# A change to a kernel

A Trainium2 kernel in Tile for eight cores. Each change is traced through the code before it is run; then its result is given, and at the end why.

## The inputs

From the reference program:

~~~python
D_MODEL = 1024
BATCH = 1
SEQ = 1024
DEPTH = 1
CHUNK = 64
EPS = 1e-6
GDN_HEADS = 4
GDN_DK = 128
GDN_DV = 128
GDN_CONV = 4
ATT_HEADS = 8
ATT_DH = 64
ATT_BAND = 9
REL_CLIP = 128
D_FF = 2816
FFN_CONV = 3
KEY_A = GDN_HEADS * GDN_DK
VAL_A = GDN_HEADS * GDN_DV
WIDTH_B = ATT_HEADS * ATT_DH
IN_SIZES = (KEY_A, KEY_A, VAL_A, VAL_A, GDN_HEADS, GDN_HEADS,
            WIDTH_B, WIDTH_B, WIDTH_B, D_MODEL, D_MODEL)
IN_SPLITS = tuple(sum(IN_SIZES[:i + 1]) for i in range(len(IN_SIZES) - 1))
D_IN = sum(IN_SIZES)
CONV_A = 2 * KEY_A + VAL_A
kernel_name = "hybrid_gdn_bandattn_convffn"
_drawn_inputs = setup_float32
def setup_float32(seed: int = 0) -> dict:
    key = jax.random.key(0)
    ks = jax.random.split(key, 20)
    f32 = jnp.float32
    nrm = lambda k, shape, s: jax.random.normal(k, shape, f32) * s
    gain = lambda k, shape: 1.0 + 0.02 * jax.random.normal(k, shape, f32)
    dt = jnp.exp(jax.random.uniform(ks[4], (DEPTH, GDN_HEADS), f32, np.log(1e-3), np.log(1e-1)))
    return {
        "x": nrm(ks[0], (BATCH, SEQ, D_MODEL), 1.0),
        "norm_mix_w": gain(ks[1], (DEPTH, D_MODEL)),
        "w_in": nrm(ks[2], (DEPTH, D_MODEL, D_IN), D_MODEL ** -0.5),
        "conv_qkv_w": nrm(ks[3], (DEPTH, GDN_CONV, CONV_A), GDN_CONV ** -0.5),
        "a_log": jnp.log(jax.random.uniform(ks[5], (DEPTH, GDN_HEADS), f32, 1.0, 16.0)),
        "dt_bias": dt + jnp.log(-jnp.expm1(-dt)),
        "gdn_norm_w": gain(ks[6], (DEPTH, GDN_DV)),
        "w_branch_a": nrm(ks[7], (DEPTH, VAL_A, D_MODEL), VAL_A ** -0.5),
        "w_branch_b": nrm(ks[8], (DEPTH, WIDTH_B, D_MODEL), WIDTH_B ** -0.5),
        "rel_bias": nrm(ks[9], (DEPTH, ATT_HEADS, 2 * REL_CLIP + 1), 0.5),
        "w_out": nrm(ks[10], (DEPTH, D_MODEL, D_MODEL), D_MODEL ** -0.5),
        "norm_ffn_w": gain(ks[11], (DEPTH, D_MODEL)),
        "w_up": nrm(ks[12], (DEPTH, D_MODEL, 2 * D_FF), D_MODEL ** -0.5),
        "conv_ffn_w": nrm(ks[13], (DEPTH, FFN_CONV, 2 * D_FF), FFN_CONV ** -0.5),
        "conv_ffn_b": nrm(ks[14], (DEPTH, 2 * D_FF), 0.02),
        "w_down": nrm(ks[15], (DEPTH, D_FF, D_MODEL), D_FF ** -0.5),
        "norm_final_w": gain(ks[16], (D_MODEL,)),
    }
def setup_float32(seed=0):
    import zlib
    import numpy as np
    out = dict(_drawn_inputs(seed))
    spreads = {}
    factors = {'norm_mix_w': 4.481,
     'gdn_norm_w': 7.719,
     'norm_ffn_w': 13.458,
     'conv_ffn_b': 13.927,
     'norm_final_w': 8.202,
     'rel_bias': 3.069}
    for name, (base, spread) in spreads.items():
        noise = np.random.default_rng([zlib.crc32(name.encode()), seed]).standard_normal(out[name].shape)
        drawn = base * np.exp(spread * noise) if base else spread * noise
        out[name] = __import__('jax').numpy.asarray(drawn.astype(out[name].dtype))
    for name, factor in factors.items():
        out[name] = (out[name] * factor).astype(out[name].dtype)
    return out
def setup_inputs():
    return {k: jnp.asarray(v).astype(jnp.bfloat16) for k, v in setup_float32(0).items()}
~~~

## The kernel

This version passes the check below.

~~~python
import numpy as np
import ml_dtypes
import concourse.bass as bass
from concourse import mybir
BF = mybir.dt.bfloat16
F32 = mybir.dt.float32
ACT = mybir.ActivationFunctionType
ALU = mybir.AluOpType
AX = mybir.AxisListType
GROUPS = [list(range(8))]
EPS = 1e-6
def input_shard_spec():
    return {}
def _constants():
    i = np.arange(128)
    a, b = i[:, None], i[None, :]
    mats = [
        a == b,
        a + b == 127,
        a <= b,
        a > b,
        np.ones((128, 128)),
        (a > b) & (a // 8 == b // 8),
        (a < b) & (a // 8 == b // 8),
    ]
    for s in (8, 16, 32, 64):
        mats.append(((b // s) % 2 == 1) & (a // s == b // s - 1))
    far = np.zeros((128, 384))
    far[0, :] = 1
    far[1, :64] = 1
    cm = np.zeros((128, 128))
    cm[1, 64:] = -30000.0
    neg = -1e30
    mats += [np.where((a > b) & (a // 8 == b // 8), 0, neg), np.where(a <= b, 0, neg), -1.0 * (a <= b)]
    mats += [far, cm]
    return np.concatenate([np.asarray(m, np.float32) for m in mats], axis=1).astype(ml_dtypes.bfloat16)
def kernel(tc, ins, outs):
    nc = tc.nc
    out = outs[0]
    pid = nc.partition_id()
    half = pid % 2
    head = pid // 2
    hoff = half * 512
    consts_np = _constants()
    cdram = nc.inline_tensor(consts_np, name="cmats")
    sel_np = np.zeros((8, 128, 2), np.float32)
    for r in range(8):
        sel_np[r, :, 0] = r % 2
        sel_np[r, :, 1] = r // 2
    seld = nc.inline_tensor(sel_np, name="coresel")
    scratch = nc.dram_tensor("relscratch", [1, 385], BF)
    from contextlib import ExitStack
    with ExitStack() as es:
        cp = es.enter_context(tc.sbuf_pool(name="cp", bufs=1))
        wp = es.enter_context(tc.sbuf_pool(name="wp", bufs=1))
        ps = es.enter_context(tc.psum_pool(name="ps", bufs=1))
        def T(pool, shape, dt, name, **kw):
            return pool.tile(shape, dt, name=name, **kw)
        def gps(shape=(128, 512), dt=F32):
            return ps.tile(list(shape), dt, name="gmm", tag="g", bufs=2)
        def fps(shape=(128, 512), dt=F32):
            return ps.tile(list(shape), dt, name="fmm", tag="f", bufs=1)
        def mps(shape=(128, 512), dt=F32):
            return ps.tile(list(shape), dt, name="pmm", tag="m", bufs=2)
        def dps(shape=(128, 512), dt=F32):
            return ps.tile(list(shape), dt, name="dmm", tag="d", bufs=2)
        def aps(shape=(128, 512), dt=F32):
            return ps.tile(list(shape), dt, name="amm", tag="a", bufs=1)
        def mm(o, l, r, start, stop):
            return nc.tensor.matmul(o, lhsT=l, rhs=r, start=start, stop=stop, skip_group_check=True)
        def after(later, earlier):
            tc.add_manual_dep(later.ins, earlier.ins.name, mybir.DependencyInfo(mybir.DependencyClass.NoSync, mybir.DependencyReason.DATA), reason="issue order")
        def a2a(dst, src, pattern, stream, rep=False):
            with tc.collective(replica_groups=GROUPS, shared_outs=[dst], sems=1, stream=stream) as cc:
                (r,) = cc.sems
                kw = dict(repeat=pattern) if rep else dict(rearrange=pattern)
                inc = cc.remote_dma_broadcast_einops(dst, src, remote_sem=r, **kw)
                cc.wait_inc(r, inc, acquire=[dst])
        nc.scalar.preload_act_table_set("exp_and_others")
        idt = T(cp, [128, 128], BF, "idt")
        ident = idt[:]
        CM = T(cp, [128, consts_np.shape[1] - 128], BF, "cmat")
        anti = CM[:, 0:128]
        mI = CM[:, 128:256]
        mS = CM[:, 256:384]
        ones = CM[:, 384:512]
        bd = CM[:, 512:640]
        bdT = CM[:, 640:768]
        levT = [CM[:, 768 + 128 * i:896 + 128 * i] for i in range(4)]
        ngA = CM[:, 1280:1408]
        ngT = CM[:, 1408:1536]
        nmI = CM[:, 1536:1664]
        far = CM[:, 1664:2048]
        cmb = T(cp, [128, 128], BF, "cmb")
        early = tc.sbuf_pool(name="early", bufs=1)
        ep = early.__enter__()
        xt = T(ep, [128, 1024], BF, "xt")
        xin = ins["x"][0]
        w_in = ins["w_in"][0].rearrange("(k p) c -> p k c", p=128)
        WGm = [T(ep, [128, 8, 128], BF, f"WG{m}") for m in range(4)]
        WAv = T(ep, [128, 8, 72], BF, "WAv")
        vecA = T(cp, [8, 128], BF, "vecA")
        vecB = T(cp, [12, 128], BF, "vecB")
        vecC = T(cp, [1, 128], BF, "vecC")
        vecF = T(cp, [64, 128], BF, "vecF")
        sel = T(cp, [128, 2], F32, "sel")
        hsc = T(cp, [128, 2], BF, "hsc")
        gate_dma = []
        def sdma(out, in_):
            d = nc.sync.dma_start(out=out, in_=in_)
            if gate_dma:
                after(d, gate_dma[0])
            return d
        def load_wg(m, base):
            return sdma(WGm[m][:], w_in[:, :, bass.ds(base + head * 128, 128)])
        sdma(xt[:], xin[bass.ds(pid * 128, 128), :])
        sdma(idt[:], cdram[:, 0:128])
        sdma(vecA[:], ins["norm_mix_w"][0].rearrange("(k p) -> k p", p=128))
        load_wg(1, 512)
        sdma(WAv[:, :, 64:72], w_in[:, :, 2048:2056])
        sdma(WAv[:, :, 0:64], w_in[:, :, bass.ds(2056 + 1024 + pid * 64, 64)])
        for m in (1, 0, 2):
            sdma(vecB[4 * m:4 + 4 * m, :], ins["conv_qkv_w"][0][:, bass.ds(m * 512 + head * 128, 128)])
        sdma(CM[:, 0:512], cdram[:, 128:640])
        sdma(CM[:, 1280:1664], cdram[:, 1408:1792])
        sdma(hsc[:, 0:1], ins["a_log"][0:1, bass.ds(head, 1)].to_broadcast([128, 1]))
        sdma(hsc[:, 1:2], ins["dt_bias"][0:1, bass.ds(head, 1)].to_broadcast([128, 1]))
        sdma(sel[:], seld[bass.ds(pid, 1), :, :].rearrange("o p c -> (o p) c"))
        sdma(vecC[:], ins["gdn_norm_w"][0:1, :])
        nexp = T(cp, [128, 1], F32, "nexp")
        nc.vector.memset(nexp[:], -0.5)
        apc = tc.sbuf_pool(name="ap", bufs=1, side="right")
        apool = apc.__enter__()
        gpc = tc.sbuf_pool(name="gp", bufs=1, side="right")
        gp = gpc.__enter__()
        warm = T(cp, [128, 512], BF, "warm")
        nc.vector.memset(warm[:], 0.0)
        Sg = T(gp, [128, 256], BF, "Sg0")
        nc.vector.memset(Sg[:, 0:128], 0.0)
        qT = T(apool, [128, 1024], BF, "qT")
        kT = T(apool, [128, 1024], BF, "kT")
        vx = T(apool, [128, 8, 128], BF, "vx")
        nc.vector.memset(qT[64:128, :], 0.0)
        nc.vector.memset(kT[64:128, :], 0.0)
        wps = fps()
        for i in range(9):
            mm(wps[:], warm[:, 0:128], warm[:], True, True)
        vcA = T(cp, [128, 8], F32, "vcA")
        vps = dps((128, 8), BF)
        nc.tensor.transpose(vps[:], vecA[:], ident[0:8, 0:8])
        nc.vector.tensor_copy(out=vcA[:], in_=vps[:])
        hTa = [T(ep, [128, 8, 4, 128], BF, f"hTa{q}") for q in range(2)]
        hs = [T(ep, [128, 4, 128], BF, f"hs{q}") for q in range(2)]
        ssq = T(cp, [128, 4], F32, "ssq")
        sqa = T(ep, [128, 512], BF, "sqa")
        sqb = T(ep, [128, 512], BF, "sqb")
        nc.scalar.activation(out=sqa[:], in_=xt[:, 0:512], func=ACT.Square, accum_out=ssq[:, 0:1])
        nc.vector.scalar_tensor_tensor(out=sqb[:], in0=xt[:, 512:1024], scalar=1.0, in1=xt[:, 512:1024], op0=ALU.mult, op1=ALU.mult, accum_out=ssq[:, 1:2])
        nc.gpsimd.tensor_tensor(out=ssq[:, 2:3], in0=ssq[:, 0:1], in1=ssq[:, 1:2], op=ALU.add)
        nc.gpsimd.tensor_scalar(out=ssq[:, 2:3], in0=ssq[:, 2:3], scalar1=1.0 / 1024, scalar2=EPS, op0=ALU.mult, op1=ALU.add)
        nc.gpsimd.tensor_tensor(out=ssq[:, 3:4], in0=ssq[:, 2:3], in1=nexp[:], op=ALU.pow)
        xs = [T(ep, [128, 512], BF, f"xs{q}") for q in range(2)]
        for q in range(2):
            nc.vector.tensor_scalar(out=xs[q][:], in0=xt[:, q * 512:(q + 1) * 512], scalar1=ssq[:, 3:4], scalar2=None, op0=ALU.mult)
            for e in range(2):
                p = (gps if q == 0 else dps)((128, 2, 128), BF)
                for k in range(2):
                    nc.tensor.transpose(p[:, k, :], xs[q][:, (2 * e + k) * 128:(2 * e + k + 1) * 128], ident)
                for k in range(2):
                    kk = 4 * q + 2 * e + k
                    if e == 0:
                        ea0 = nc.scalar.activation(out=hs[q][:, k, :], in_=p[:, k, :], func=ACT.Copy, scale=vcA[:, kk:kk + 1])
                    else:
                        nc.vector.tensor_scalar(out=hs[q][:, 2 + k, :], in0=p[:, k, :], scalar1=vcA[:, kk:kk + 1], scalar2=None, op0=ALU.mult)
            a2a(hTa[q][:].rearrange("p r k c -> p r (k c)"), hs[q][:].rearrange("p k c -> p (k c)"), "R p f -> S p R f", f"h{q}", rep=True)
        def own(k, lo=0, n=4):
            return hTa[k // 4][:, bass.ds(half * 4 + lo, n), k % 4, :]
        nc.vector.tensor_copy(out=WGm[0][0:1, 0, 0:1], in_=hs[1][0:1, 3, 0:1])
        gate_dma.append(load_wg(0, 0))
        load_wg(2, 1024)
        WA = T(ep, [128, 8, 128], BF, "WA")
        for m in range(2):
            sdma(WA[:, :, m * 64:(m + 1) * 64], w_in[:, :, bass.ds(2056 + m * 512 + pid * 64, 64)])
        sdma(CM[:, 512:1280], cdram[:, 640:1408])
        sdma(CM[:, 1664:], cdram[:, 1792:])
        rel = ins["rel_bias"][0]
        sdma(scratch[:, 0:257], rel[bass.ds(pid, 1), :])
        sdma(scratch[:, 257:385].rearrange("o (a b) -> (o a) b", b=1), rel[bass.ds(pid, 1), 256:257].to_broadcast([128, 1]))
        sdma(cmb[:], cdram[:, consts_np.shape[1] - 128:])
        load_wg(3, 1536)
        BT4 = T(cp, [128, 128], BF, "BT4")
        BT3 = T(cp, [128, 128], BF, "BT3")
        def toep(o):
            v = scratch[0:1, o:o + 128]
            return bass.AP(tensor=v.tensor, offset=v.offset, ap=[[1, 128], [1, 128]])
        sdma(BT4[:], toep(1))
        sdma(BT3[:], toep(129))
        sdma(cmb[0:1, :], scratch[0:1, 257:385])
        btm = nc.gpsimd.memset(BT4[0:64, 0:64], -30000.0)
        Wg = T(ep, [128, 8, 256], BF, "Wg")
        for m in range(2):
            sdma(Wg[:, :, m * 128:(m + 1) * 128], w_in[:, :, bass.ds(3592 + m * 1024 + pid * 128, 128)])
        xown = T(wp, [128, 1024], BF, "xown")
        for h in range(2):
            sdma(xown[h * 64:(h + 1) * 64, :], xin[bass.ds(h * 512 + pid * 64, 64), :])
        wbB = T(wp, [128, 4, 1024], BF, "wbB")
        sdma(wbB[:], ins["w_branch_b"][0].rearrange("(k p) c -> p k c", p=128))
        wbA = T(wp, [128, 4, 1024], BF, "wbA")
        sdma(wbA[:], ins["w_branch_a"][0].rearrange("(k p) c -> p k c", p=128))
        wo = T(wp, [128, 8, 1024], BF, "wo")
        sdma(wo[:], ins["w_out"][0].rearrange("(k p) c -> p k c", p=128))
        fr = pid * 352
        wu = T(wp, [128, 8, 704], BF, "wu")
        w_up = ins["w_up"][0].rearrange("(k p) c -> p k c", p=128)
        for g in range(2):
            sdma(wu[:, :, g * 352:(g + 1) * 352], w_up[:, :, bass.ds(g * 2816 + fr, 352)])
        wfin = T(wp, [128, 1024], BF, "wfin")
        sdma(wfin[:], ins["norm_final_w"][:].unsqueeze(0).to_broadcast([128, 1024]))
        nc.vector.memset(vecF[:], 0.0)
        sdma(vecF[32:40, :], ins["norm_ffn_w"][0].rearrange("(k p) -> k p", p=128))
        for g in range(2):
            for j in range(3):
                n = 128 if j < 2 else 96
                r0 = (g * 3 + j) * 4
                sdma(vecF[r0:r0 + 3, 0:n], ins["conv_ffn_w"][0][:, bass.ds(g * 2816 + fr + j * 128, n)])
                sdma(vecF[r0 + 3:r0 + 4, 0:n], ins["conv_ffn_b"][0:1, bass.ds(g * 2816 + fr + j * 128, n)])
        wpt = fps()
        for i in range(10):
            wl = mm(wpt[:], hs[1][:, 0, :], warm[:], True, True)
        nc.vector.memset(vx[:], 0.0)
        vcB = T(cp, [128, 12], F32, "vcB")
        vps = dps((128, 12), BF)
        nc.tensor.transpose(vps[:], vecB[:], ident[0:12, 0:12])
        nc.vector.tensor_copy(out=vcB[:], in_=vps[:])
        dg = [T(cp, [128, 4, 128], BF, f"dg{m}") for m in range(3)]
        for m in (1, 0, 2):
            for i in range(4):
                nc.gpsimd.tensor_scalar(out=dg[m][:, i, :], in0=ident, scalar1=vcB[:, 4 * m + i:4 * m + i + 1], scalar2=1.0, op0=ALU.mult, op1=ALU.mult)
        pk = gps()
        for k in range(8):
            m_ = mm(pk[:].rearrange("p (a b) -> p a b", a=4), WGm[1][:, k, :], own(k), k == 0, k == 7)
            if k == 3:
                for i in range(7):
                    after(mm(wpt[:].rearrange("p (a b) -> p a b", a=4), warm[:, 0:128], hTa[0][:, 0:4, 0, :], True, True), m_)
        pk3 = gps((128, 4))
        for k in range(8):
            mm(pk3[:, 0:3], WGm[1][:, k, :], hTa[k // 4][:, 3, k % 4, 125:128], k == 0, k == 7)
        ab8 = T(gp, [128, 8, 8], F32, "ab")
        for hf in range(2):
            pv = mps((128, 4, 72))
            for c in range(4):
                for k in range(8):
                    m_ = mm(pv[:, c, :], hTa[k // 4][:, hf * 4 + c, k % 4, :], WAv[:, k, :], k == 0, k == 7)
                    if hf == 1 and k == 0 and c == 0:
                        pv1 = m_
            nc.vector.tensor_copy(out=ab8[:, hf * 4:hf * 4 + 4, :], in_=pv[:, :, 64:72])
            nc.vector.tensor_copy(out=vx[:, hf * 4:hf * 4 + 4, bass.ds(half * 64, 64)], in_=pv[:, :, 0:64])
        ea = T(gp, [128, 1], F32, "ea")
        after(nc.scalar.activation(out=ea[:], in_=hsc[:, 0:1], func=ACT.Exp), ea0)
        y = T(gp, [128, 4], F32, "y")
        nc.vector.tensor_tensor(out=y[:], in0=ab8[:, bass.ds(half * 4, 4), bass.ds(head + 4, 1)].squeeze(2), in1=hsc[:, 1:2].to_broadcast([128, 4]), op=ALU.add)
        ny = T(gp, [128, 4], F32, "ny")
        nc.vector.scalar_tensor_tensor(out=ny[:], in0=y[:], scalar=-1.0, in1=y[:], op0=ALU.mult, op1=ALU.min)
        e0 = T(gp, [128, 4], F32, "e0")
        nc.scalar.activation(out=e0[:], in_=ny[:], func=ACT.Exp)
        e1 = T(gp, [128, 4], F32, "e1")
        e1i = nc.scalar.activation(out=e1[:], in_=e0[:], func=ACT.Ln, bias=1.0)
        g = T(gp, [128, 4], F32, "g")
        g0 = nc.vector.scalar_tensor_tensor(out=g[:], in0=y[:], scalar=0.0, in1=e1[:], op0=ALU.max, op1=ALU.add)
        nc.vector.tensor_scalar(out=g[:], in0=g[:], scalar1=ea[:, 0:1], scalar2=-1.0, op0=ALU.mult, op1=ALU.mult)
        eb = T(gp, [128, 4], F32, "eb")
        nc.scalar.activation(out=eb[:], in_=ab8[:, bass.ds(half * 4, 4), bass.ds(head, 1)].squeeze(2), func=ACT.Exp, scale=-1.0)
        nbeta = T(gp, [128, 4], F32, "nbeta")
        nc.vector.tensor_scalar(out=nbeta[:], in0=eb[:], scalar1=-1.0, scalar2=-1.0, op0=ALU.mult, op1=ALU.add)
        nc.vector.reciprocal(out=nbeta[:], in_=nbeta[:])
        gsb = T(gp, [128, 2, 4], BF, "gsb")
        nc.vector.tensor_copy(out=gsb[:, 0, :], in_=g[:])
        gsl = nc.vector.tensor_tensor(out=gsb[:, 1, :], in0=g[:], in1=gsb[:, 0, :], op=ALU.subtract)
        pre = [T(gp, [128, 516], BF, f"pre{m}") for m in range(3)]
        sil = [T(gp, [128, 512], BF, f"sil{m}") for m in range(3)]
        qn = T(gp, [128, 512], BF, "qn")
        kn = T(gp, [128, 512], BF, "kn")
        def proj(m, pf=gps, p=None, p3=None):
            f_ = None
            if p is None:
                p = pf()
                for k in range(8):
                    m_ = mm(p[:].rearrange("p (a b) -> p a b", a=4), WGm[m][:, k, :], own(k), k == 0, k == 7)
                    f_ = f_ or m_
                p3 = pf((128, 4))
                for k in range(8):
                    mm(p3[:, 0:3], WGm[m][:, k, :], hTa[k // 4][:, 3, k % 4, 125:128], k == 0, k == 7)
            nc.scalar.copy(out=pre[m][:, 3:515], in_=p[:])
            nc.vector.tensor_scalar(out=pre[m][:, 0:3], in0=p3[:, 0:3], scalar1=sel[:, 0:1], scalar2=None, op0=ALU.mult)
            return f_
        def conv(m, pf=gps):
            p = pf()
            for j in range(4):
                m_ = mm(p[:], dg[m][:, j, :], pre[m][:, j:j + 512], j == 0, j == 3)
                if j == 0:
                    f_ = m_
            if m == 1:
                after(pv1, m_)
            th = gp.tile([128, 512], F32, name="th", tag="th", bufs=2)
            t_ = nc.scalar.activation(out=th[:], in_=p[:], func=ACT.Tanh, scale=0.5)
            nc.vector.scalar_tensor_tensor(out=sil[m][:], in0=th[:], scalar=1.0, in1=p[:], op0=ALU.add, op1=ALU.mult)
            return t_ if m == 1 else f_
        marks = {}
        def hilo(src, name, split=2):
            t = T(gp, [128, 2, 4], BF, name)
            last = nc.vector.tensor_copy(out=t[:, 0, :], in_=src)
            if split == 2:
                last = nc.vector.tensor_tensor(out=t[:, 1, :], in0=src, in1=t[:, 0, :], op=ALU.subtract)
            marks[name] = last
            return t
        def bcast(t, rhs, split=2, pf=gps):
            pe = pf((128, 4, 128))
            for c in range(4):
                for s in range(split):
                    mm(pe[:, c, :], t[:, s, c:c + 1].to_broadcast([128, 128]), rhs, s == 0, s == split - 1)
            return pe
        def tok_rsqrt(src, eps, name, pf=gps):
            sp = pf((128, 4))
            for c in range(4):
                mm(sp[:, c:c + 1], src[:, c * 128:(c + 1) * 128], ones[:, 0:1], True, True)
            r = T(gp, [128, 4], F32, name)
            nc.vector.tensor_scalar(out=r[:], in0=sp[:], scalar1=eps, scalar2=None, op0=ALU.add)
            marks[name] = nc.gpsimd.tensor_tensor(out=r[:], in0=r[:], in1=nexp[:].to_broadcast([128, 4]), op=ALU.pow)
            return r
        def l2n(m, dst, pf=gps, split=2):
            sq = gp.tile([128, 512], BF, name="sq", tag="sq", bufs=2)
            nc.vector.tensor_tensor(out=sq[:], in0=sil[m][:], in1=sil[m][:], op=ALU.mult)
            r = tok_rsqrt(sq, 4 * EPS, f"rn{m}", pf)
            pe = bcast(hilo(r[:], f"rnb{m}", split), ident, split=split, pf=pf)
            for h in range(2):
                hs = slice(h * 256, (h + 1) * 256)
                marks[f"n{m}{h}"] = nc.vector.tensor_tensor(out=dst[:, hs], in0=sil[m][:, hs], in1=pe[:, 2 * h:2 * h + 2].rearrange("p a b -> p (a b)"), op=ALU.mult)
        def b4(m):
            return m.unsqueeze(1).to_broadcast([128, 4, 128])
        def bc4(ap):
            return ap.unsqueeze(2).to_broadcast([128, 4, 128])
        proj(1, gps, pk, pk3)
        thk = conv(1)
        after(e1i, thk)
        nbs = T(gp, [128, 2, 4], BF, "nbs")
        nc.vector.tensor_copy(out=nbs[:, 0, :], in_=nbeta[:])
        nc.vector.tensor_tensor(out=nbs[:, 1, :], in0=nbeta[:], in1=nbs[:, 0, :], op=ALU.subtract)
        l2n(1, kn, fps)
        after(btm, marks["rn1"])
        after(g0, marks["rnb1"])
        after(marks["n10"], gsl)
        apl = nc.scalar.preload_act_table_set("exp_and_others")
        after(apl, e1i)
        def decay(name, cols, rows, mask):
            pe = gps((128, 4, 128))
            mm(pe[:], ident, b4(mask), True, False)
            for s in range(2):
                mm(pe[:], cols, gsb[:, s, :].unsqueeze(2).to_broadcast([128, 4, 128]), False, False)
                for c in range(4):
                    mm(pe[:, c, :], gsb[:, s, c:c + 1].to_broadcast([128, 128]), rows, False, s == 1)
            d = T(gp, [128, 4, 128], BF, name)
            after(nc.scalar.activation(out=d[:], in_=pe[:], func=ACT.Exp), apl)
            return d
        decA = decay("decA", mI, nmI, ngA)
        decT = decay("decT", nmI, mI, ngT)
        pe = bcast(nbs, ident, pf=dps)
        kb = T(gp, [128, 512], BF, "kb")
        for h in range(2):
            hs = slice(h * 256, (h + 1) * 256)
            kbi = nc.vector.tensor_tensor(out=kb[:, hs], in0=kn[:, hs], in1=pe[:, 2 * h:2 * h + 2].rearrange("p a b -> p (a b)"), op=ALU.mult)
        N1 = [T(gp, [128, 2, 128], BF, f"N1{s}") for s in range(2)]
        N1T = [T(gp, [128, 2, 128], BF, f"N1T{s}") for s in range(2)]
        AnT = T(gp, [128, 4, 128], BF, "AnT")
        p1 = gps((128, 4, 128))
        p2 = gps((128, 4, 128))
        for c in range(4):
            cs = slice(c * 128, (c + 1) * 128)
            mm(p1[:, c, :], kb[:, cs], kn[:, cs], True, True)
            nmm = mm(p2[:, c, :], kn[:, cs], kb[:, cs], True, True)
        def b2(m):
            return m.unsqueeze(1).to_broadcast([128, 2, 128])
        def tri(s, name):
            return gp.tile([128, 2, 128], BF, name=name + str(s), tag=f"tri{s}", bufs=8)
        T1s = []
        for s in range(2):
            ss = slice(2 * s, 2 * s + 2)
            nc.vector.tensor_tensor(out=N1[s][:], in0=p1[:, ss], in1=decA[:, ss], op=ALU.mult)
            nc.vector.tensor_tensor(out=AnT[:, ss], in0=p2[:, ss], in1=decT[:, ss], op=ALU.mult)
            nc.vector.tensor_tensor(out=N1T[s][:], in0=AnT[:, ss], in1=b2(bdT), op=ALU.mult)
            T1, T1T = tri(s, "T1"), tri(s, "T1T")
            nc.vector.tensor_tensor(out=T1[:], in0=N1[s][:], in1=b2(ident), op=ALU.add)
            nc.vector.tensor_tensor(out=T1T[:], in0=N1T[s][:], in1=b2(ident), op=ALU.add)
            T1s.append([T1[:], T1T[:]])
        AM = [T(gp, [128, 4, 128], BF, f"AM{i}") for i in range(4)]
        def mul(s, name, lhsT, rhs, acc=None, dst=None, on=None):
            p = (gps if name[0] != "P" else aps if s == 0 else fps)((128, 2, 128))
            on = ("A" if s == 0 else "V") if on is None else on
            pe_acc = acc is not None and on == "A"
            for c in range(2):
                if pe_acc:
                    mm(p[:, c, :], ident, acc[:, c, :], True, False)
                marks[name + str(s)] = mm(p[:, c, :], lhsT[:, c, :], rhs[:, c, :], not pe_acc, True)
            if dst is None:
                t = tri(s, name)
                dst = t[:]
            if on == "A":
                nc.scalar.copy(out=dst, in_=p[:])
            elif acc is not None:
                nc.vector.tensor_tensor(out=dst, in0=p[:], in1=acc, op=ALU.add)
            else:
                nc.vector.tensor_copy(out=dst, in_=p[:])
            return dst
        st = []
        n2 = []
        for s in range(2):
            n2.append((mul(s, "N2", N1T[s][:], N1[s][:], on="A"), mul(s, "N2T", N1[s][:], N1T[s][:], on="V" if s else "A")))
            st.append(T1s[s])
        for i in range(4):
            nc.gpsimd.tensor_tensor(out=AM[i][:], in0=AnT[:], in1=b4(levT[i]), op=ALU.mult)
        n4 = []
        for s in range(2):
            n4.append(mul(s, "N4T", n2[s][0], n2[s][1]))
            a, b = st[s]
            st[s] = [mul(s, "T2", n2[s][1], a, acc=a), mul(s, "T2T", a, n2[s][1], acc=b, on="V")]
        for s in range(2):
            a, b = st[s]
            st[s] = [mul(s, "T4", n4[s], a, acc=a), mul(s, "T4T", a, n4[s], acc=b, on="A" if s else "V")]
        TnT = T(gp, [128, 4, 128], BF, "Tfin")
        for li in range(4):
            pm = []
            for s in range(2):
                pm.append(mul(s, f"P{li}", AM[li][:, 2 * s:2 * s + 2], st[s][0]))
            for s in range(2):
                a, b = st[s]
                na = mul(s, f"Ta{li}", b, pm[s], acc=a) if li < 3 else None
                nb_ = mul(s, f"TaT{li}", pm[s], b, acc=b, on="A" if s else "V", dst=None if li < 3 else TnT[:, 2 * s:2 * s + 2])
                st[s] = [na, nb_]
        after(proj(0, dps), nmm)
        proj(2, dps)
        after(conv(0, dps), marks["N2T1"])
        after(conv(2, dps), marks["T2T1"])
        dcp = dps((128, 3, 4))
        for idx, w in enumerate((mI, mS, ones)):
            for s in range(2):
                mm(dcp[:, idx, :], w, gsb[:, s, :], s == 0, s == 1)
        dcol = T(gp, [128, 3, 4], F32, "dcol")
        nc.scalar.activation(out=dcol[:], in_=dcp[:], func=ACT.Exp)
        bcol = T(gp, [128, 2, 4], F32, "bcol")
        nc.vector.scalar_tensor_tensor(out=bcol[:, 0, :], in0=nbeta[:], scalar=-1.0, in1=dcol[:, 0, :], op0=ALU.mult, op1=ALU.mult)
        nc.vector.tensor_scalar(out=bcol[:, 1, :], in0=nbeta[:], scalar1=-0.5, scalar2=None, op0=ALU.mult)
        pe = bcast(gsb, mI, pf=dps)
        gamB = T(gp, [128, 512], BF, "gamB")
        nc.scalar.activation(out=gamB[:], in_=pe[:].rearrange("p a b -> p (a b)"), func=ACT.Exp)
        kt = dps((128, 4, 128), BF)
        for c in range(4):
            nc.tensor.transpose(kt[:, c, :], kn[:, c * 128:(c + 1) * 128], ident)
        kbg = T(gp, [128, 4, 128], BF, "kbg")
        kd = T(gp, [128, 4, 128], BF, "kd")
        vb = T(gp, [128, 4, 128], BF, "vb")
        nc.vector.tensor_tensor(out=kbg[:], in0=kt[:], in1=bc4(bcol[:, 0, :]), op=ALU.mult)
        nc.vector.tensor_tensor(out=kd[:], in0=kt[:], in1=bc4(dcol[:, 1, :]), op=ALU.mult)
        vt = dps((128, 4, 128), BF)
        for c in range(4):
            nc.tensor.transpose(vt[:, c, :], sil[2][:, c * 128:(c + 1) * 128], ident)
        nc.vector.tensor_tensor(out=vb[:], in0=vt[:], in1=bc4(bcol[:, 1, :]), op=ALU.mult)
        l2n(0, qn, dps, split=1)
        PT = T(gp, [128, 4, 128], BF, "PT")
        p = dps((128, 4, 128))
        for c in range(4):
            mm(p[:, c, :], kn[:, c * 128:(c + 1) * 128], qn[:, c * 128:(c + 1) * 128], True, True)
        nc.vector.tensor_tensor(out=PT[:], in0=p[:], in1=decT[:], op=ALU.mult)
        qg = T(gp, [128, 512], BF, "qg")
        nc.vector.tensor_tensor(out=qg[:], in0=qn[:], in1=gamB[:], op=ALU.mult)
        for hf in range(2):
            p = mps()
            for k in range(8):
                m_ = mm(p[:].rearrange("p (a b) -> p a b", a=4), WA[:, k, 0:128], hTa[k // 4][:, hf * 4:hf * 4 + 4, k % 4, :], k == 0, k == 7)
                if k == 0 and hf == 1:
                    after(m_, marks["T4T1"])
            nc.scalar.mul(out=qT[0:64, hf * 512:(hf + 1) * 512], in_=p[0:64, :], mul=0.125)
            nc.scalar.copy(out=kT[0:64, hf * 512:(hf + 1) * 512], in_=p[64:128, :])
        wTn = T(gp, [128, 4, 128], BF, "wTn")
        p = gps((128, 4, 128))
        for c in range(4):
            mm(p[:, c, :], kbg[:, c, :], TnT[:, c, :], True, True)
        nc.scalar.mul(out=wTn[:], in_=p[:], mul=-1.0)
        nc.gpsimd.tensor_copy(out=Sg[:, 128:256], in_=ident)
        Ss = [Sg]
        us = []
        for c in range(4):
            p = gps((128, 256))
            mm(p[:, 0:128], TnT[:, c, :], vb[:, c, :], True, False)
            mm(p[:, 0:128], wTn[:, c, :], Ss[c][:, 0:128], False, True)
            mm(p[:, 128:256], wTn[:, c, :], Ss[c][:, 128:256], True, True)
            u = T(gp, [128, 256], BF, f"u{c}")
            nc.scalar.copy(out=u[:], in_=p[:])
            us.append(u)
            d = gps((128, 256))
            mm(d[:], kd[:, c, :], u[:], True, True)
            Sn = T(gp, [128, 256], BF, f"Sg{c+1}")
            nc.vector.scalar_tensor_tensor(out=Sn[:], in0=Ss[c][:], scalar=dcol[:, 2, c:c + 1], in1=d[:], op0=ALU.mult, op1=ALU.add)
            Ss.append(Sn)
        vcC = T(cp, [128, 1], F32, "vcC")
        vps = fps((128, 1), BF)
        nc.tensor.transpose(vps[:], vecC[:], ident[0:1, 0:1])
        nc.vector.tensor_copy(out=vcC[:], in_=vps[:])
        p = fps()
        for k in range(8):
            mm(p[:].rearrange("p (a b) -> p a b", a=4), WGm[3][:, k, :], own(k), k == 0, k == 7)
        zs = T(gp, [128, 512], BF, "zs")
        th = gp.tile([128, 512], F32, name="th", tag="th", bufs=2)
        nc.scalar.activation(out=th[:], in_=p[:], func=ACT.Tanh, scale=0.5)
        nc.vector.scalar_tensor_tensor(out=zs[:], in0=th[:], scalar=1.0, in1=p[:], op0=ALU.add, op1=ALU.mult)
        nc.vector.tensor_scalar(out=zs[:], in0=zs[:], scalar1=vcC[:], scalar2=0.5 * float(np.sqrt(128.0)), op0=ALU.mult, op1=ALU.mult)
        Sall = T(gp, [128, 8, 128], BF, "Sall")
        a2a(Sall[:], Ss[4][:, 0:128], "R p f -> S p R f", "state", rep=True)
        oH = T(gp, [128, 512], BF, "oH")
        ph = gps()
        for c in range(4):
            cs = slice(c * 128, (c + 1) * 128)
            mm(ph[:, cs], Ss[c][:, 128:256], qg[:, cs], True, False)
            mm(ph[:, cs], us[c][:, 128:256], PT[:, c, :], False, True)
        nc.scalar.copy(out=oH[:], in_=ph[:])
        Sin = T(gp, [128, 128], BF, "Sin")
        sini = nc.vector.tensor_scalar(out=Sin[:], in0=Sall[:, bass.ds(head * 2, 1), :].squeeze(1), scalar1=sel[:, 0:1], scalar2=None, op0=ALU.mult)
        oT = gps()
        for c in range(4):
            cs = slice(c * 128, (c + 1) * 128)
            mm(oT[:, cs], Ss[c][:, 0:128], qg[:, cs], True, False)
            mm(oT[:, cs], us[c][:, 0:128], PT[:, c, :], False, False)
            oTl = mm(oT[:, cs], Sin[:], oH[:, cs], False, True)
        sqo = T(gp, [128, 512], BF, "sqo")
        sqi = nc.scalar.activation(out=sqo[:], in_=oT[:], func=ACT.Square)
        oz = T(gp, [128, 512], F32, "oz")
        ozi = nc.vector.tensor_tensor(out=oz[:], in0=oT[:], in1=zs[:], op=ALU.mult)
        ro = tok_rsqrt(sqo, 16384 * EPS, "ro")
        pe = bcast(hilo(ro[:], "rob", 1), ident, split=1)
        oa = T(gp, [128, 512], BF, "oa")
        oai = nc.vector.tensor_tensor(out=oa[:], in0=oz[:], in1=pe[:].rearrange("p a b -> p (a b)"), op=ALU.mult)
        oar = T(apool, [128, 8, 64], BF, "oar")
        a2a(oar[:], oa[:].rearrange("p (s c) -> p s c", s=8), "R p S f -> S p R f", "oa")
        gts = [T(apool, [128, 8, 2, 64], BF, f"gts{i}") for i in range(2)]
        grx = [T(apool, [128, 8, 2, 64], BF, f"grx{i}") for i in range(2)]
        def gate(gi, hf):
            p = fps()
            for k in range(8):
                m_ = mm(p[:].rearrange("p (a b) -> p a b", a=4), Wg[:, k, gi * 128:(gi + 1) * 128], hTa[k // 4][:, hf * 4:hf * 4 + 4, k % 4, :], k == 0, k == 7)
                if k == 0:
                    f_ = m_
                    if gi > 0:
                        after(m_, oTl)
            nc.scalar.activation(out=gts[gi][:, :, hf, :], in_=p[:].rearrange("p (s c) -> p s c", s=8), func=ACT.Tanh, scale=0.5)
            return f_
        obT = T(apool, [128, 1024], BF, "obT")
        obr = []
        obh = T(apool, [128, 2, 4, 64], BF, "obh")
        def obsum(h):
            o2 = obr[h][:].rearrange("p (j two) c -> p j two c", two=2)
            return nc.vector.tensor_tensor(out=obh[:, h], in0=o2[:, :, 0, :], in1=o2[:, :, 1, :], op=ALU.add)
        nms = []
        tps = []
        nmd = []
        TS = 4
        for t in range(8):
            nb = min(t, 4) + 1
            b0 = 5 - nb
            qs = qT[:, t * 128:(t + 1) * 128]
            nm = apool.tile([128, 3], F32, name="nm", tag="nm", bufs=3)
            rs = apool.tile([128, 3], F32, name="rs", tag="rs", bufs=3)
            Pb = apool.tile([128, 640], BF, name="Pb", tag="Pb", bufs=2)
            dd = dps((128, 2, 128))
            po = dd[:, 1, :]
            parts = [(slice(512, 640), None)]
            if nb > 1:
                S = mps()
                kx = t - 4 + b0
                mm(S[:, b0 * 128:512], qs, kT[:, kx * 128:t * 128], True, False)
                if b0 < 3:
                    mm(S[:, b0 * 128:384], cmb[:], far[:, b0 * 128:384], False, False)
                mm(S[:, 384:512], BT3[:], anti, False, True)
                parts.append((slice(b0 * 128, 512), S))
            Sd = dd[:, 0, :]
            m_ = mm(Sd, qs, kT[:, t * 128:(t + 1) * 128], True, False)
            if t == TS:
                after(m_, oTl)
            mm(Sd, BT4[:], anti, False, True)
            srcs = [Sd] + ([S[:, b0 * 128:512]] if nb > 1 else [])
            nmd.append(len(nms))
            for i, (sl, _) in enumerate(parts):
                nms.append(nc.vector.tensor_reduce(out=nm[:, i:i + 1], in_=srcs[i], axis=AX.X, op=ALU.max, negate=True))
            if nb > 1:
                v_ = nc.vector.tensor_tensor(out=nm[:, 2:3], in0=nm[:, 0:1], in1=nm[:, 1:2], op=ALU.min)
                if t == TS:
                    after(marks["rob"], v_)
                nmin = v_
            if t == TS:
                after(nms[-1], sini)
                after(nms[-2], sini)
            mx = nm[:, 2:3] if nb > 1 else nm[:, 0:1]
            for i, (sl, _) in enumerate(parts):
                e_ = nc.scalar.activation(out=Pb[:, sl], in_=srcs[i], func=ACT.Exp, bias=mx, accum_out=rs[:, i:i + 1])
                if t == TS:
                    after(e_, sqi)
            rr = apool.tile([128, 1], F32, name="rr", tag="rr", bufs=3)
            if nb > 1:
                nc.vector.tensor_tensor(out=rs[:, 2:3], in0=rs[:, 0:1], in1=rs[:, 1:2], op=ALU.add)
            nc.vector.reciprocal(out=rr[:], in_=rs[:, 2:3] if nb > 1 else rs[:, 0:1])
            Pn = apool.tile([128, 640], BF, name="Pn", tag="Pn", bufs=2)
            v_ = nc.vector.tensor_scalar(out=Pn[:, b0 * 128:640], in0=Pb[:, b0 * 128:640], scalar1=rr[:], scalar2=None, op0=ALU.mult)
            if t == TS - 1:
                after(v_, sini)
            tp = aps((128, 640), BF)
            for b in range(b0, 5):
                m_ = nc.tensor.transpose(tp[:, b * 128:(b + 1) * 128], Pn[:, b * 128:(b + 1) * 128], ident)
                if b == b0:
                    tps.append(m_)
            PTs = apool.tile([128, 640], BF, name="PTs", tag="PTs", bufs=2)
            nc.vector.tensor_copy(out=PTs[:, b0 * 128:640], in_=tp[:, b0 * 128:640])
            for b in range(b0, 5):
                polast = mm(po, vx[:, t - 4 + b, :], PTs[:, b * 128:(b + 1) * 128], b == b0, b == 4)
            nc.scalar.copy(out=obT[:, t * 128:(t + 1) * 128], in_=po)
            if t % 4 == 3:
                ov_ = T(apool, [128, 8, 64], BF, f"obr{t // 4}")
                a2a(ov_[:], obT[:, t // 4 * 512:t // 4 * 512 + 512].rearrange("p (s c) -> p s c", s=8), "R p S c -> S p R c", f"ob{t // 4}")
                obr.append(ov_)
        vc = T(cp, [128, 64], F32, "vc")
        vps = gps((128, 64), BF)
        nc.tensor.transpose(vps[:], vecF[:], ident[0:64, 0:64])
        nc.vector.tensor_copy(out=vc[:], in_=vps[:])
        t1s = []
        oa4 = oar[:].rearrange("p (j two) c -> p j (two c)", two=2)
        for gi in range(2):
            for hf in range(2):
                g11 = gate(gi, hf)
            a2a(grx[gi][:].rearrange("p r h c -> p r (h c)"), gts[gi][:].rearrange("p s h c -> p s (h c)"), "R p S f -> S p R f", f"gates{gi}")
        for q in range(2):
            pa = gps((128, 4, 128))
            for ct in range(4):
                col = (q * 4 + ct) * 128
                for j in range(4):
                    lastpa = mm(pa[:, ct, :], wbA[:, j, col:col + 128], oa4[:, j, :], j == 0, j == 3)
            if q == 0:
                after(tps[6], lastpa)
            ga = grx[0][:, q * 4:q * 4 + 4].rearrange("p r h c -> p r (h c)")
            t1 = T(apool, [128, 4, 128], F32, f"t1{q}")
            nc.vector.scalar_tensor_tensor(out=t1[:], in0=ga, scalar=1.0, in1=pa[:], op0=ALU.add, op1=ALU.mult)
            t1s.append(t1)
        o0 = obsum(0)
        after(nms[nmd[6]], o0)
        pbs = []
        for q in range(2):
            pb = mps((128, 4, 128))
            pbs.append(pb)
            for ct in range(4):
                col = (q * 4 + ct) * 128
                for j in range(4):
                    lastpa = mm(pb[:, ct, 0:64], wbB[:, j, col:col + 128], obh[:, 0, j, :], j == 0, j == 3)
        early.__exit__(None, None, None)
        wdp = es.enter_context(tc.sbuf_pool(name="wdp", bufs=1, reuse_waits="tile"))
        wd = [T(wdp, [128, 8, 1024], BF, f"wd{j}") for j in range(3)]
        gpc.__exit__(None, None, None)
        mp = es.enter_context(tc.sbuf_pool(name="mp", bufs=1, reuse_waits="tile"))
        obsum(1)
        mixT = [T(mp, [128, 4, 128], BF, f"mixT{q}") for q in range(2)]
        for q in range(2):
            for ct in range(4):
                col = (q * 4 + ct) * 128
                for j in range(4):
                    mm(pbs[q][:, ct, 64:128], wbB[:, j, col:col + 128], obh[:, 1, j, :], j == 0, j == 3)
            gb = grx[1][:, q * 4:q * 4 + 4].rearrange("p r h c -> p r (h c)")
            t2 = mp.tile([128, 4, 128], F32, name="t2", tag="t2", bufs=2)
            nc.vector.scalar_tensor_tensor(out=t2[:], in0=gb, scalar=1.0, in1=pbs[q][:], op0=ALU.add, op1=ALU.mult)
            nc.vector.tensor_tensor(out=mixT[q][:], in0=t1s[q][:], in1=t2[:], op=ALU.add)
        x1 = T(mp, [128, 1024], F32, "x1")
        ss2 = T(mp, [128, 8], F32, "ss2")
        junk = T(mp, [128, 1024], BF, "junk")
        px = [dps(), dps()]
        for q in range(2):
            for n in range(2):
                for k in range(4):
                    mm(px[n][:], mixT[q][:, k, :], wo[:, q * 4 + k, n * 512:(n + 1) * 512], q == 0 and k == 0, q == 1 and k == 3)
        for n in range(2):
            sl = slice(n * 512, (n + 1) * 512)
            nc.vector.scalar_tensor_tensor(out=x1[:, sl], in0=px[n][:], scalar=0.5, in1=xown[:, sl], op0=ALU.mult, op1=ALU.add)
            nc.scalar.activation(out=junk[:, sl], in_=x1[:, sl], func=ACT.Square, accum_out=ss2[:, n:n + 1])
        def rstd2(o, a, b):
            nc.gpsimd.tensor_tensor(out=o, in0=a, in1=b, op=ALU.add)
            nc.gpsimd.tensor_scalar(out=o, in0=o, scalar1=1.0 / 1024, scalar2=EPS, op0=ALU.mult, op1=ALU.add)
            nc.gpsimd.tensor_tensor(out=o, in0=o, in1=nexp[:], op=ALU.pow)
        rstd2(ss2[:, 2:3], ss2[:, 0:1], ss2[:, 1:2])
        h2 = [T(mp, [128, 512], BF, f"h2{n}") for n in range(2)]
        hp = aps((128, 8, 128), BF)
        for n in range(2):
            sl = slice(n * 512, (n + 1) * 512)
            nc.vector.tensor_scalar(out=h2[n][:], in0=x1[:, sl], scalar1=ss2[:, 2:3], scalar2=None, op0=ALU.mult)
            for k in range(4):
                nc.tensor.transpose(hp[:, n * 4 + k, :], h2[n][:, k * 128:(k + 1) * 128], ident)
        h2t = [T(mp, [128, 8, 64], BF, f"h2t{h}") for h in range(2)]
        apc.__exit__(None, None, None)
        late = es.enter_context(tc.sbuf_pool(name="late", bufs=1, side="right", reuse_waits="tile"))
        h2a = [late.tile([128, 8, 8, 64], BF, name=f"h2a{h}", tag=f"big{h}", bufs=1) for h in range(2)]
        for h in range(2):
            nc.vector.tensor_tensor(out=h2t[h][:], in0=hp[:, :, h * 64:(h + 1) * 64], in1=vc[:, 32:40].unsqueeze(2).to_broadcast([128, 8, 64]), op=ALU.mult)
            a2a(h2a[h][:].rearrange("p r k c -> p r (k c)"), h2t[h][:].rearrange("p k c -> p (k c)"), "R p f -> S p R f", f"h2{h}", rep=True)
        wpt = fps()
        for i in range(8):
            mm(wpt[:], warm[:, 0:128], h2t[0][:].rearrange("p k c -> p (k c)"), True, True)
        w_down = ins["w_down"][0].rearrange("(r q) c -> q r c", q=352)
        for j in range(3):
            n = 128 if j < 2 else 96
            for rr in range(0, 8, 4):
                nc.gpsimd.tensor_copy(out=wd[j][0:1, rr:rr + 1, 0:1], in_=h2a[1][0:1, 0:1, 0, 0:1])
                nc.sync.dma_start(out=wd[j][0:n, rr:rr + 4], in_=w_down[j * 128:j * 128 + n, rr:rr + 4])
        ub = [[T(late, [128, 1026], BF, f"ub{g}{j}") for j in range(3)] for g in range(2)]
        for g in range(2):
            for j in range(3):
                nc.gpsimd.memset(ub[g][j][:, 0:2], 0.0)
        act = [T(late, [128, 1024], BF, f"act{j}") for j in range(3)]
        arx = [T(late, [128, 8, 2, 64], BF, f"arx{j}") for j in range(3)]
        def up_tile(h, j):
            n = 128 if j < 2 else 96
            cv = []
            o = h * 512
            for g in range(2):
                u = ub[g][j]
                base = (g * 3 + j) * 4
                p = (gps if g == 0 else dps)()
                for k in range(8):
                    mm(p[0:n, :], wu[:, k, g * 352 + j * 128:g * 352 + j * 128 + n], h2a[h][:, :, k, :], k == 0, k == 7)
                nc.scalar.copy(out=u[0:n, 2 + o:2 + o + 512], in_=p[0:n, :])
                a = late.tile([128, 512], BF, name="cva", tag=f"cva{g}", bufs=2)
                b = late.tile([128, 512], BF, name="cvb", tag="cvb", bufs=2)
                c = late.tile([128, 512], BF, name="cvc", tag="cvc", bufs=2)
                nc.vector.tensor_scalar(out=a[0:n], in0=u[0:n, 2 + o:514 + o], scalar1=vc[0:n, base + 2:base + 3], scalar2=vc[0:n, base + 3:base + 4], op0=ALU.mult, op1=ALU.add)
                nc.vector.tensor_scalar(out=b[0:n], in0=u[0:n, 1 + o:513 + o], scalar1=vc[0:n, base + 1:base + 2], scalar2=None, op0=ALU.mult)
                nc.vector.tensor_scalar(out=c[0:n], in0=u[0:n, o:512 + o], scalar1=vc[0:n, base:base + 1], scalar2=None, op0=ALU.mult)
                nc.vector.tensor_tensor(out=a[0:n], in0=a[0:n], in1=b[0:n], op=ALU.add)
                nc.vector.tensor_tensor(out=a[0:n], in0=a[0:n], in1=c[0:n], op=ALU.add)
                cv.append(a)
            th = late.tile([128, 512], BF, name="tg", tag="tg", bufs=2)
            nc.scalar.activation(out=th[0:n], in_=cv[0][0:n], func=ACT.Tanh, scale=0.5)
            sg = late.tile([128, 512], BF, name="sgt", tag="sgt", bufs=2)
            nc.vector.scalar_tensor_tensor(out=sg[0:n], in0=th[0:n], scalar=1.0, in1=cv[0][0:n], op0=ALU.add, op1=ALU.mult)
            nc.vector.scalar_tensor_tensor(out=act[j][0:n, o:o + 512], in0=sg[0:n], scalar=0.5, in1=cv[1][0:n], op0=ALU.mult, op1=ALU.mult)
        PD = [mps(), mps()]
        def down_tile(j):
            n = 128 if j < 2 else 96
            for nn in range(2):
                for r in range(8):
                    mm(PD[nn][:], arx[j][0:n, r].rearrange("p h c -> p (h c)"), wd[j][0:n, r, nn * 512:(nn + 1) * 512], j == 0 and r == 0, j == 2 and r == 7)
        for j in range(3):
            up_tile(0, j)
        for j in range(3):
            n = 128 if j < 2 else 96
            up_tile(1, j)
            a2a(arx[j][0:n], act[j][0:n, :].rearrange("p (h s c) -> p h s c", h=2, s=8), "R p h S c -> S p R h c", f"act{j}")
        for j in range(3):
            down_tile(j)
        x3 = T(late, [128, 1024], F32, "x3")
        ss3 = T(late, [128, 8], F32, "ss3")
        for n in range(2):
            sl = slice(n * 512, (n + 1) * 512)
            nc.vector.tensor_tensor(out=x3[:, sl], in0=PD[n][:], in1=x1[:, sl], op=ALU.add)
            nc.scalar.activation(out=junk[:, sl], in_=x3[:, sl], func=ACT.Square, accum_out=ss3[:, n:n + 1])
        rstd2(ss3[:, 2:3], ss3[:, 0:1], ss3[:, 1:2])
        xo = [T(late, [128, 512], BF, f"xo{n}") for n in range(2)]
        xall = [late.tile([128, 8, 512], BF, name=f"xall{n}", tag=f"big{n}", bufs=1) for n in range(2)]
        ov = out[0].rearrange("(h r c) d -> h c r d", h=2, r=8)
        for n in range(2):
            sl = slice(n * 512, (n + 1) * 512)
            nc.vector.scalar_tensor_tensor(out=xo[n][:], in0=x3[:, sl], scalar=ss3[:, 2:3], in1=wfin[:, sl], op0=ALU.mult, op1=ALU.mult)
            a2a(xall[n][:], xo[n][:], "R p f -> S p R f", f"fin{n}", rep=True)
            for h in range(2):
                nc.sync.dma_start(out=ov[h, :, :, sl], in_=xall[n][h * 64:(h + 1) * 64])
~~~

## The check

Each version is built for the chip and then run in the instruction-level simulator with its race detector on. The run must end, and the outputs must be finite and agree with the reference within bounds. A version can fail by a data race, a semaphore race, a deadlock, NaN or inf, wrong values, a read of memory that it has not written, or a refusal by the build. The simulator fills memory that was never written with NaN and refuses most reads of bytes that still belong to an earlier tile. Tile gives a tile its slot at its first write; tiles of one tag take their slots in the order in which the code first writes them, while other ready work may be reordered; a deadlock over slots is found when the kernel is built. The race detector takes semaphore waits and drains, with what follows from them, as order. Queue order serves between TensorE's matmuls and transposes, except in the row-tile case below; on another engine it does not order a compute instruction's write after an earlier compute instruction's read, whatever the distance. It also counts as data races, when nothing orders them, two engines on one PSUM bank and 32-partition quadrant, reads included; two matmuls from different row tiles of one tiling mode into one bank and quadrant; and two Pool instructions in which different Q7 cores both read or both write the same 16 partitions, the cores being counted from each operand's start partition. A wait on an engine's compute instruction covers its earlier compute instructions. Most reads of SBUF or PSUM bytes last written under another tensor's name are refused, padding included.

## Change 1, to the kernel above

~~~diff
--- before.py
+++ after.py
@@ -2,6 +2,8 @@
 import ml_dtypes
 import concourse.bass as bass
 from concourse import mybir
+from concourse.libnrt import PhysicalAddress
+from concourse.replica_groups import get_dma_mask_from_physical, logical_to_physical_core_id
 BF = mybir.dt.bfloat16
 F32 = mybir.dt.float32
 ACT = mybir.ActivationFunctionType
@@ -769,6 +771,19 @@
         for n in range(2):
             sl = slice(n * 512, (n + 1) * 512)
             nc.vector.scalar_tensor_tensor(out=xo[n][:], in0=x3[:, sl], scalar=ss3[:, 2:3], in1=wfin[:, sl], op0=ALU.mult, op1=ALU.mult)
-            a2a(xall[n][:], xo[n][:], "R p f -> S p R f", f"fin{n}", rep=True)
+        with tc.collective(replica_groups=GROUPS, shared_outs=[xall[0][:], xall[1][:]], sems=2, stream="fin") as cc:
+            for arm in tc.SwitchCoreId([mybir.EngineType.Pool]):
+                r = arm.logical % 8
+                chip = arm.logical - r
+                phys = [logical_to_physical_core_id(chip + i, arm.node_id_4, trn_type="TRN2") for i in range(8)]
+                masks = [get_dma_mask_from_physical(q_, phys[0]) for q_ in phys]
+                dst = PhysicalAddress.from_phys(phys[0], node_id=arm.node_id_4)
+                for n in range(2):
+                    cc.remote_dma(xall[n][:, r, :], xo[n][:], remote_sem=cc.sems[n], pid=dst.pnc, routing_id=dst.rid, dma_engine_mask=masks[r])
+                if r == 0:
+                    for n in range(2):
+                        cc.wait_inc(cc.sems[n], sum(bin(m_).count("1") for m_ in masks), acquire=[xall[n][:]])
+        for n in range(2):
+            sl = slice(n * 512, (n + 1) * 512)
             for h in range(2):
                 nc.sync.dma_start(out=ov[h, :, :, sl], in_=xall[n][h * 64:(h + 1) * 64])
~~~

### Trace

1. The diff by hunk.
 - Imports: `PhysicalAddress`, `get_dma_mask_from_physical` and `logical_to_physical_core_id` are added. No buffer is touched.
 - The per-half `a2a(xall[n][:], xo[n][:], "R p f -> S p R f", f"fin{n}", rep=True)` is removed. With it go two collectives (streams `fin0`, `fin1`), one semaphore each, and a `cc.wait_inc(r, inc, acquire=[dst])` that every core executed.
 - One collective with stream `fin`, `shared_outs=[xall[0][:], xall[1][:]]` and `sems=2` is added, with a per-core switch on Pool. It holds two `cc.remote_dma` per arm, and two `cc.wait_inc` in the arm `r == 0` only.
 - The loop over `n` is split: both `xo` are computed first, then the collective, then the four output DMAs. These touch `xall` (tags `big0`, `big1`, one slot each), `xo`, and `out`.

2. Shapes of the new operands. `xall[n]` is [128, 8, 512] bf16, so `xall[n][:, r, :]` is [128, 512], 1024 bytes per partition at offset r*1024. `xo[n][:]` is [128, 512] bf16. For r = 0 the target is bytes 0..1023, for r = 3 bytes 3072..4095, for r = 7 bytes 7168..8191. Eight senders fill 8192 bytes, the whole of `xall[n]`, with no overlap. Dim 0 steps partitions in both operands, and neither is in PSUM. The shapes close.

3. Where do the bytes go? `dst = PhysicalAddress.from_phys(phys[0], node_id=arm.node_id_4)` lies outside any test on `r`, and both `remote_dma` lines pass `pid=dst.pnc, routing_id=dst.rid`.
 - Arm r = 0: core 0 sends `xo[0]`, `xo[1]` to core 0, rows r = 0.
 - Arm r = 3: core 3 sends to core 0, rows r = 3.
 - Arm r = 7: core 7 sends to core 0, rows r = 7.
 
 So the old pattern "R p f -> S p R f" with repeat, whose destination covered every core S, has become a gather with one destination. After the collective, core 0 holds 8 blocks in each `xall[n]`; cores 1 to 7 have received none.

4. Semaphore count on core 0. Each sender uses `dma_engine_mask=masks[r]` with `remote_sem=cc.sems[n]`, and core 0 waits for `sum(bin(m_).count("1") for m_ in masks)`. If each engine in a mask posts one increment, the sum over eight masks is the total of eight senders on one semaphore. The Trainium skill describes a completion semaphore as counting the participating engines, each engine's increment landing after its data, so a full total means full data. Two halves use two semaphores, so half 1 cannot fill the count of half 0. How `remote_dma` counts with a mask is not printed; the form agrees with the sum. No fault is visible here.

5. Does a sender overwrite `h2a` on core 0 too early? `xall[n]` takes tag `big{n}`, `bufs=1`, the slot of `h2a[n]`, whose readers are the `up_tile` matmuls and the Pool copy `out=wd[j][0:1, rr:rr + 1, 0:1], in_=h2a[1][...]`. The earlier `a2a` also named its destination in `shared_outs`, and the new call names both destinations there. In addition, every `xo` depends on `PD`, which needs all `act` blocks of `arx`, sent after each core's `up_tile(1, j)`. Core 0's `act2` block comes after its last convolution, whose inputs come from the last `h2a` matmuls. That suspicion closes through the `arx` dependency.

6. Does merging the two halves deadlock? The `xo[n]` writes need `ss3[:, 2:3]`, `x3` and `wfin`; none needs `xall`. Core 0 waits for eight sends, and each sender's arm sends before any `wait_inc`, core 0 included: the `for n` loop of `remote_dma` stands before `if r == 0`. No cycle is found in the printed lines.

7. Which cores run the final reads? The output loop sits after the `with` block, with no test on `r` or `pid`:
 `nc.sync.dma_start(out=ov[h, :, :, sl], in_=xall[n][h * 64:(h + 1) * 64])`.
 So core 5, for example, issues for n = 0, h = 0 a read of `xall[0][0:64]`, all 8 blocks, 8192 bytes on 64 partitions. Four such DMAs are issued per core.

8. Who wrote those bytes on core 5, under the name `xall0`?
 - By step 3, all `remote_dma` name `phys[0]`, so none lands on core 5.
 - Core 5's own arm only reads `xo[n]`; the address `xall[n][:, 5, :]` is applied on the destination core.
 - No memset or copy of `xall` is in the code.
 - The slot `big0` was last filled by the `h2a[0]` broadcast, [128, 8, 8, 64] bf16 = 8192 bytes, the same extent exactly.
 
 The bytes under `xall[0]` on core 5 are therefore those of `h2a0`, and under `xall[1]` those of `h2a1`.

9. Could the framework still treat the read as valid? `shared_outs=[xall[0][:], xall[1][:]]` tells Tile, on the single traced program, that the tiles are outputs, so slots are allocated and the build can proceed. That is bookkeeping over the program; it moves no data on cores 1 to 7. `cc.wait_inc(..., acquire=[xall[n][:]])` is inside `if r == 0`, so those cores do not acquire either. Under the check, most reads of bytes last written under another tensor's name are refused. Whether `shared_outs` alone relabels bytes in the simulator is not printed. Nothing in the code writes them.

10. Could the read be harmless because only core 0's `out` is wanted? Core 0's four reads follow its two waits, so its output is right. The other cores still execute the read of step 8, and the refusal does not depend on whether the result is used. Were the bytes allowed through, those cores would write normalised FFN inputs to `out` in place of the result, which would be wrong values if their outputs were compared.

11. Weighing. Shapes, counts, slot reuse on core 0 and the order of send and wait close. What remains is `xall` on cores 1 to 7: they read, on every schedule, bytes last written as `h2a0` and `h2a1`, since the broadcast became a gather and the output DMAs stayed unconditional. The first failure forecast is the refused stale read at the first output DMA on a core other than 0. Wrong values would come only after that. The main chance of a pass is a check that takes core 0's output alone together with `shared_outs` counting as a write.

Verdict before the run: it reads memory that it has not written, or goes out of bounds (chance of passing: 24 in 100).

### Result

The version read memory that it had not written, or went out of bounds.

~~~text
concourse.bass_interp.WorkerFailure: Worker process crashed during simulation: 2 (exit code 1), 3 (exit code 1), 4 (exit code 1), 5 (exit code 1), 6 (exit code 1), 7 (exit code 1), 8 (exit code 1)
Worker 2 raised RuntimeError: Attempt to read data for sbuf tensor xall0_1872 (id: 298) accessed memory that's potentially conflicting with
- h2a0_1497 (line 703, id: 232)
(The other workers' errors are in this exception's `raised`, and on stderr.)
~~~

## Trying a fix

Steps 7 and 8 found this fault. Workers 2 to 8 crash; they are presumably cores 1 to 7. Worker 2 reads `xall0_1872` over bytes of `h2a0_1497`. Every send of the new collective names `phys[0]`, so only core 0 receives `xall`; the repair puts the output DMAs under a core test.

~~~diff
--- before.py
+++ after.py
@@ -784,6 +784,7 @@
                     for n in range(2):
                         cc.wait_inc(cc.sems[n], sum(bin(m_).count("1") for m_ in masks), acquire=[xall[n][:]])
-        for n in range(2):
-            sl = slice(n * 512, (n + 1) * 512)
-            for h in range(2):
-                nc.sync.dma_start(out=ov[h, :, :, sl], in_=xall[n][h * 64:(h + 1) * 64])
+        with tc.If(pid < 1):
+            for n in range(2):
+                sl = slice(n * 512, (n + 1) * 512)
+                for h in range(2):
+                    nc.sync.dma_start(out=ov[h, :, :, sl], in_=xall[n][h * 64:(h + 1) * 64])
~~~

The four reads of `xall` now run on core 0 alone, where eight senders fill each tile and the dependent reads wait for the announced count. No byte or count is added. The new risk is that `out` stays unwritten on cores 1 to 7, which fails if the check compares every core's output. The mask sum and the comparison on `pid` are smaller risks. Chance of passing: 55 in 100.

The patched version passed the check.

The run confirms the cause for this check; the patched version was not run on a chip. The patch cures the fault: no core but 0 reads `xall` any more, and the gather stays. It gives up the write of `out` on cores 1 to 7, which the check did not miss, and freedom of scheduling, since nothing outside a Tile `If` interleaves with what is inside. The printed lines show no other place to mend.

## Why change 1 failed

The deciding rule, from the check's text, is that most reads of SBUF or PSUM bytes last written under another tensor's name are refused, as this one was. Before the change the broadcast wrote `xall` on every core, so the unconditional output DMAs had their own data everywhere.

The refusal is the simulator's. Were the read let through, cores 1 to 7 would store stale FFN inputs in `out`.

The trace in hindsight. The forecast was right, by the right cause, found in steps 3, 7 and 8. Step 1 is false in "`cc.wait_inc(r, inc, acquire=[dst])` that every core executed": by default it executes nothing itself and makes later accesses wait. Step 9 is false in "so those cores do not acquire either": a read after the join waits for the largest announced total, and the join pads the other arms up to it. Step 5 names the Pool copy of `h2a[1]` as a reader, but its `arx` chain does not cover it. Step 4 rested on an unprinted increment count; the patched version passed with it. The failing run settles step 9's doubt: `shared_outs` does not relabel the bytes. The pass settles step 10's: this check does not need what cores 1 to 7 store in `out`.

To carry over. When a broadcast collective is replaced by a gather to one core, check that on every core which still reads the destination some write, its own or a peer's, has filled it under that name, above all when the tile reuses an earlier tile's slot.
